# A change to a kernel

A Trainium2 kernel in Tile for eight cores. Each change is traced through the code before it is run; then its result is given, and at the end why.

## The inputs

From the reference program:

~~~python
D_MODEL = 1024
BATCH = 1
SEQ = 1024
DEPTH = 1
GLA_HEADS = 4
GLA_HEAD_K = 64
GLA_HEAD_V = 128
GLA_DK = GLA_HEADS * GLA_HEAD_K
GLA_DV = GLA_HEADS * GLA_HEAD_V
GLA_GATE_RANK = 16
GLA_GATE_TAU = 16.0
GLA_CHUNK = 64
GLA_NORM_EPS = 1e-5
RWKV_HEADS = 8
RWKV_HEAD = 64
RWKV_DIM = RWKV_HEADS * RWKV_HEAD
RWKV_DECAY_RANK = 64
RWKV_ICLR_RANK = 64
RWKV_GATE_RANK = 128
RWKV_GN_EPS = 64e-5
ATT_HEADS = 8
ATT_HEAD = 64
ATT_DIM = ATT_HEADS * ATT_HEAD
DILATED_PATTERNS = ((128, 1), (512, 4), (2048, 16))
ATT_BLOCK = 128
N_BRANCH = 3
FFN_HIDDEN = -(-8 * D_MODEL // (3 * 256)) * 256
LN_EPS = 1e-5
DEEPNORM_ALPHA = (2 * DEPTH) ** 0.25
DEEPNORM_BETA = (8 * DEPTH) ** -0.25
GLA_WIDTHS = (GLA_DK, GLA_DK, GLA_DV, GLA_GATE_RANK, GLA_DV)
RWKV_WIDTHS = (RWKV_DIM, RWKV_DIM, RWKV_DIM, RWKV_DECAY_RANK, RWKV_ICLR_RANK, RWKV_GATE_RANK)
ATT_WIDTHS = (ATT_DIM, ATT_DIM, ATT_DIM)
RWKV_IN = sum(RWKV_WIDTHS)
D_IN = sum(GROUP_WIDTHS)
_first_inputs = setup_float32
~~~

The reference program's inputs, by name, type and shape, before any split over the cores:

~~~text
x: bfloat16 [1, 1024, 1024]
c: bfloat16 [1, 1024]
w_ada: bfloat16 [1, 1024, 6144]
b_ada: bfloat16 [1, 6144]
w_in: bfloat16 [1, 1024, 7952]
gla_w_alpha: bfloat16 [1, 16, 256]
gla_b_alpha: bfloat16 [1, 256]
gla_norm_g: bfloat16 [1, 128]
rwkv_mu: bfloat16 [1, 1792]
rwkv_w0: bfloat16 [1, 512]
rwkv_w_up: bfloat16 [1, 64, 512]
rwkv_a0: bfloat16 [1, 512]
rwkv_a_up: bfloat16 [1, 64, 512]
rwkv_g_up: bfloat16 [1, 128, 512]
rwkv_k_k: bfloat16 [1, 512]
rwkv_k_a: bfloat16 [1, 512]
rwkv_r_k: bfloat16 [1, 8, 64]
rwkv_gn_g: bfloat16 [1, 512]
rwkv_gn_b: bfloat16 [1, 512]
w_branch: bfloat16 [1, 3, 512, 1024]
w_out: bfloat16 [1, 1024, 1024]
ln1_g: bfloat16 [1, 1024]
ln1_b: bfloat16 [1, 1024]
ffn_w1: bfloat16 [1, 1024, 5632]
ffn_w2: bfloat16 [1, 2816, 1024]
ln2_g: bfloat16 [1, 1024]
ln2_b: bfloat16 [1, 1024]
~~~

## The kernel

This version passes the check below. Parts that the changes do not touch are left out, as marked.

~~~python
import numpy as np
import ml_dtypes
import concourse.bass as bass
import concourse.tile as tile
from concourse import mybir
from concourse.libnrt import PhysicalAddress, get_dma_mask_from_physical, logical_to_physical_core_id
DEBUG = False
DBGN = []
BF = mybir.dt.bfloat16
F32 = mybir.dt.float32
ALU = mybir.AluOpType
ACT = mybir.ActivationFunctionType
AX = mybir.AxisListType
ET = mybir.EngineType
GROUPS = [list(range(8))]
ALPHA = 2.0 ** 0.25
C0 = float(np.exp(-0.5))
HEAD8 = ("core_a", "core_b", "hbm")
PAIR4 = ("core_a", "core_b")
R0 = 1552
A0 = 3344
G0 = 4880
def input_shard_spec():
    return {
        "gla_w_alpha": (None, None, PAIR4),
        "gla_b_alpha": (None, PAIR4),
        "rwkv_w0": (None, HEAD8),
        "rwkv_w_up": (None, None, HEAD8),
# ... lines 29 to 36 left out
def _bf(a):
    return np.asarray(a, np.float32).astype(ml_dtypes.bfloat16)
def _host_consts():
# ... lines 40 to 43 left out
    X = same & (j < i)
    I = same & (j <= i)
    L = same & (j > i)
# ... lines 47 to 65 left out
    def logn(dist):
        n = ((dist >= 0) & (dist <= 128)).astype(np.float32)
        n += (dist >= 0) & (dist <= 512) & (dist % 4 == 0)
        n += (dist >= 0) & (dist % 16 == 0)
        return np.where(n > 0, np.log(np.maximum(n, 1)), -30000.0)
    a = p[:, None]
    b = p[None, :]
    ms = np.concatenate([logn(128 * d + a - b) for d in range(7, -1, -1)], 1)
    am = ms
    t = np.arange(1024)
    al = np.stack(
        [np.stack([2.0 ** -(h + 1) * (t // 128) * 128, 2.0 ** -(h + 1) * (t % 128)]) for h in range(8)]
    )
    return _bf(small), _bf(am), _bf(al)
def kernel(tc, ins, outs):
    nc = tc.nc
    DBGN.clear()
    ins = {n: a[tuple(slice(None) for _ in a.shape)] for n, a in ins.items()}
    V, S, P, T = nc.vector, nc.scalar, nc.gpsimd, nc.tensor
    def dbg(name, ap):
        if DEBUG:
            d = nc.dram_tensor("dbg_" + name, list(ap.shape), ap.dtype, kind="Internal")
            nc.sync.dma_start(out=d[tuple(slice(None) for _ in ap.shape)], in_=ap)
            DBGN.append("dbg_" + name)
    small_np, am_np, al_np = _host_consts()
    small_d = nc.inline_tensor(small_np, "c_small")
    am_d = nc.inline_tensor(am_np, "c_am")
    al_d = nc.inline_tensor(al_np, "c_al")
    pid = nc.sync.partition_id()
    pidv = nc.vector.partition_id()
    wi = ins["w_in"][0].rearrange("(k p) n -> p k n", p=128)
    def mm(out, lhsT, rhs, start=True, stop=True):
        T.matmul(out, lhsT, rhs, start=start, stop=stop)
    from contextlib import ExitStack
    es = ExitStack()
    with es:
        cp = es.enter_context(tc.sbuf_pool(name="cp", bufs=1))
# ... lines 103 to 107 left out
        def pm(shape, dt=F32, tag="m", name="pm"):
            return ps.tile(shape, dt, tag=tag, bufs={"m": 1, "r": 2, "s": 2, "a": 2, "g": 1}[tag], name=name)
        KB = 1024
        def bt(off_kb, shape, name, dt=BF):
            return big.tile(shape, dt, offset=int(off_kb * KB), name=name)
        c2 = cp.tile([128, 8], BF, name="c2")
        nc.scalar.dma_start(out=c2[:], in_=ins["c"][0].rearrange("(k p) -> p k", p=128))
        csm = cp.tile([128, 384 + 512 + 256 + 384 + 64], BF, name="csm")
# ... lines 116 to 123 left out
        i64 = csm[:, 1536:1600]
        wav = ins["w_ada"][0].rearrange("(k p) n -> p k n", p=128)
        wada1 = bt(0, [128, 8, 256], "wada1")
        brow1 = cp.tile([1, 256], BF, name="brow1")
        brow2 = cp.tile([1, 512], BF, name="brow2")
        wada2 = bt(86, [128, 8, 512], "wada2")
        xb = bt(12, [128, 8, 1024], "xb")
        xv = ins["x"][0].rearrange("(t p) d -> p t d", p=128)
        wraw = bt(28, [128, 8, 192], "wraw")
        wO = bt(31, [128, 8, 320], "wO")
        wL = bt(42, [128, 8, 128], "wL")
        wQK = bt(44, [128, 8, 128], "wQK")
        wga = cp.tile([128, 8, 16], BF, name="wga")
        walpha = cp.tile([16, 64], BF, name="walpha")
        balpha = cp.tile([1, 64], BF, name="balpha")
        mub = cp.tile([128, 192], BF, name="mub")
        mucb = cp.tile([128, 2], BF, name="mucb")
        blk = cp.tile([128, 128], BF, name="blk")
        P.memset(blk[:], 0.0)
        wa0 = cp.tile([1, 128], BF, name="wa0")
        ln8 = cp.tile([8, 2, 128], BF, name="ln8")
        gup = cp.tile([128, 512], BF, name="gup")
        am = cp.tile([128, 1024], BF, name="am")
        QT = mix.tile([66, 1024], BF, name="QT")
        KT = mix.tile([66, 1024], BF, name="KT")
        P.memset(QT[64:66, :], 1.0)
        xo = row.tile([128, 1024], BF, name="xo")
        def bcast(src, n, name, pool=cp, eng=None):
            t_ = pool.tile([128, n], BF, name=name)
            (eng or nc.sync).dma_start(out=t_[:], in_=src.partition_broadcast(128))
            return t_
        ones = cp.tile([1, 128], BF, name="ones")
        P.memset(ones[:], 1.0)
        onec = cp.tile([128, 1], BF, name="onec")
        P.memset(onec[:], 1.0)
        nhalf = cp.tile([128, 8], F32, name="nhalf")
        P.memset(nhalf[:], -0.5)
        modm1 = cp.tile([128, 2], F32, name="modm1")
        cth = cp.tile([128, 8], F32, name="cth")
        S.activation(cth[:], c2[:], ACT.Tanh, scale=0.5)
        ct2 = cp.tile([128, 8], F32, name="ct2")
        V.scalar_tensor_tensor(out=ct2[:], in0=cth[:], scalar=1.0, in1=c2[:], op0=ALU.add, op1=ALU.mult)
        cT = cp.tile([128, 8], BF, name="cT")
        V.tensor_scalar(cT[:], ct2[:], 0.5, None, ALU.mult)
        def modpart(w, brow, n, out):
            pmod = pm([128, 8], name="pmod", tag="g")
            for b in range(n):
                for k in range(8):
                    mm(pmod[:, b:b + 1], w[:, k, 128 * b:128 * b + 128], cT[:, k:k + 1], start=(k == 0), stop=False)
                mm(pmod[:, b:b + 1], brow[:, 128 * b:128 * b + 128], ones[:, 0:1], start=False, stop=True)
            V.tensor_copy(out=out, in_=pmod[:, 0:n])
        def allgather(dst, src, pat, stream):
            with tc.collective(replica_groups=GROUPS, shared_outs=[dst], sems=1, stream=stream) as cc:
                (recv,) = cc.sems
                n = cc.remote_dma_broadcast_einops(dst, src, remote_sem=recv, repeat=pat)
                cc.wait_inc(recv, n, acquire=[dst])
        def alltoall(dst, src, stream):
            with tc.collective(replica_groups=GROUPS, shared_outs=[dst], sems=1, stream=stream) as cc:
                (recv,) = cc.sems
                n = cc.remote_dma_broadcast_einops(dst, src, remote_sem=recv, rearrange="R P S F -> S P R F")
                cc.wait_inc(recv, n, acquire=[dst])
        sy = nc.sync
        hp = pid // 2
        with tc.manual_schedule(engines={ET.SP}):
            sy.dma_start(out=wada1[:], in_=wav[:, :, bass.ds(pid * 256, 256)])
            sy.dma_start(out=brow1[:], in_=ins["b_ada"][:, bass.ds(pid * 256, 256)])
            sy.dma_start(out=xo[:], in_=ins["x"][0, bass.ds(pid * 128, 128), :])
            modpart(wada1, brow1, 2, modm1[:])
            for q in range(2):
                sy.dma_start(out=xb[:, 2 * q:2 * q + 2, :], in_=xv[:, 2 * q:2 * q + 2, :])
            V.tensor_copy(out=wL[0:1, 0, 0:1], in_=modm1[0:1, 0:1])
            sy.dma_start(out=wL[:], in_=wi[:, :, R0 + 1536:R0 + 1664])
            for q in range(3):
                sy.dma_start(out=wraw[:, :, 64 * q:64 * q + 64], in_=wi[:, :, bass.ds(pid * 64 + (R0 + 512 * q), 64)])
            for q in range(3):
                sy.dma_start(
                    out=mub[:, 64 * q:64 * q + 64],
                    in_=ins["rwkv_mu"][0, bass.ds(pid * 64 + 512 * q, 64)].partition_broadcast(128),
                )
            sy.dma_start(out=mucb[:, 0:1], in_=ins["rwkv_mu"][0, 1536:1664].rearrange("(p o) -> p o", o=1))
            sy.dma_start(out=mucb[:, 1:2], in_=ins["rwkv_mu"][0, 1664:1792].rearrange("(p o) -> p o", o=1))
            for q in range(2, 4):
                sy.dma_start(out=xb[:, 2 * q:2 * q + 2, :], in_=xv[:, 2 * q:2 * q + 2, :])
            sy.dma_start(out=csm[:, 128:1600], in_=small_d[:, 128:1600])
            sy.dma_start(out=blk[0:64, 0:64], in_=ins["rwkv_w_up"][0])
            sy.dma_start(out=blk[64:128, 64:128], in_=ins["rwkv_a_up"][0])
            sy.dma_start(out=wa0[:, 0:64], in_=ins["rwkv_w0"])
            sy.dma_start(out=wa0[:, 64:128], in_=ins["rwkv_a0"])
            kkb = bcast(ins["rwkv_k_k"][0], 64, "kkb")
            kab = bcast(ins["rwkv_k_a"][0], 64, "kab")
            rkb = bcast(ins["rwkv_r_k"][0, 0], 64, "rkb")
            gngb = bcast(ins["rwkv_gn_g"][0], 64, "gngb")
            gnbb = bcast(ins["rwkv_gn_b"][0], 64, "gnbb")
            sy.dma_start(out=wga[:], in_=wi[:, :, 1024:1040])
            sy.dma_start(out=walpha[:], in_=ins["gla_w_alpha"][0])
            sy.dma_start(out=balpha[:], in_=ins["gla_b_alpha"])
            sy.dma_start(out=wO[:, :, 64:128], in_=wi[:, :, bass.ds(pid * 64 + 512, 64)])
            sy.dma_start(out=wO[:, :, 128:192], in_=wi[:, :, bass.ds(pid * 64 + (A0 + 1024), 64)])
            sy.dma_start(out=wO[:, :, 192:256], in_=wi[:, :, bass.ds(hp * 64, 64)])
            sy.dma_start(out=wO[:, :, 256:320], in_=wi[:, :, bass.ds(hp * 64 + 256, 64)])
            sy.dma_start(out=wQK[:, :, 0:64], in_=wi[:, :, bass.ds(pid * 64 + A0, 64)])
            sy.dma_start(out=wQK[:, :, 64:128], in_=wi[:, :, bass.ds(pid * 64 + (A0 + 512), 64)])
            sy.dma_start(out=am[:], in_=am_d[:, :])
            sy.dma_start(out=KT[64:66, :], in_=al_d[bass.ds(pid, 1), :, :].rearrange("o r t -> (o r) t"))
            sy.dma_start(out=wada2[:], in_=wav[:, :, bass.ds(pid * 512 + 2048, 512)])
            sy.dma_start(out=brow2[:], in_=ins["b_ada"][:, bass.ds(pid * 512 + 2048, 512)])
            wglo = bt(102, [128, 8, 128], "wglo")
            sy.dma_start(out=wglo[:], in_=wi[:, :, R0 + 1664:R0 + 1792])
            sy.dma_start(out=gup[:], in_=ins["rwkv_g_up"][0])
            ngb = bcast(ins["gla_norm_g"][0], 128, "ngb")
            sy.dma_start(out=ln8[:, 0, :], in_=ins["ln1_g"][0].rearrange("(k p) -> k p", p=128))
            sy.dma_start(out=ln8[:, 1, :], in_=ins["ln1_b"][0].rearrange("(k p) -> k p", p=128))
            wgt = bt(94, [128, 8, 448], "wgt")
            for n in range(3):
                sy.dma_start(out=wgt[:, :, 128 * n:128 * n + 128], in_=wi[:, :, bass.ds(pid * 128 + (G0 + 1024 * n), 128)])
            sy.dma_start(out=wgt[:, :, 384:448], in_=wi[:, :, bass.ds(pid * 64 + 1040, 64)])
            wbr = bt(46, [128, 12, 1024], "wbr")
            for n in range(3):
                sy.dma_start(out=wbr[:, 4 * n:4 * n + 4, :], in_=ins["w_branch"][0, n].rearrange("(k p) d -> p k d", p=128))
            wo = bt(70, [128, 8, 1024], "wo")
            wov = ins["w_out"][0].rearrange("(k p) d -> p k d", p=128)
            for i_ in range(2):
                sy.dma_start(out=wo[:, 4 * i_:4 * i_ + 4, :], in_=wov[:, 4 * i_:4 * i_ + 4, :])
        def rsqrt(out, in_, n):
            P.tensor_tensor(out=out, in0=in_, in1=nhalf[:, 0:n], op=ALU.pow)
        mod1 = cp.tile([128, 8, 2], F32, name="mod1")
        allgather(mod1[:], modm1[:], "R p f -> S p R f", "mod1")
        mod1f = mod1[:].rearrange("p a b -> p (a b)")
        sh1 = mod1f[:, 0:8]
        sc1p = cp.tile([128, 8], F32, name="sc1p")
        uT = bt(104, [128, 8, 1026], "uT")
        P.memset(uT[:, :, 0:1], 0.0)
        uo = row.tile([128, 8, 130], BF, name="uo")
        plown = cp.tile([128, 128], BF, name="plown")
        def own_raw():
            px = pm([128, 8, 128], BF, tag="a", name="pxo")
            for k in range(8):
                T.transpose(px[:, k, :], xo[:, 128 * k:128 * k + 128], ident)
            V.tensor_copy(out=uo[:, :, 1:129], in_=px[:])
        def own_mod():
            for k in range(8):
                us = uo[:, k, 1:129]
                if k % 2 == 0:
                    V.tensor_scalar(us, us, sc1p[:, k:k + 1], sh1[:, k:k + 1], ALU.mult, ALU.add)
                else:
                    S.activation(us, us, ACT.Identity, bias=sh1[:, k:k + 1], scale=sc1p[:, k:k + 1])
            pl = pm([128, 128], name="pl", tag="m")
            for k in range(8):
                mm(pl[:], wL[:, k, :], uo[:, k, 1:129], start=(k == 0), stop=(k == 7))
            return pl
        def make_u(h):
            for t in range(4 * h, 4 * h + 4):
                px = pm([128, 8, 128], BF, tag="r" if t % 4 < 2 else "s", name="px")
                for k in range(8):
                    T.transpose(px[:, k, :], xb[:, t, 128 * k:128 * k + 128], ident)
                if t % 2 == 0:
                    V.tensor_copy(out=uT[:, :, 1 + 128 * t:129 + 128 * t], in_=px[:])
                else:
                    S.copy(uT[:, :, 1 + 128 * t:129 + 128 * t], px[:])
            if h == 0:
                V.tensor_scalar(sc1p[:], mod1f[:, 8:16], 1.0, None, ALU.add)
                pl = own_mod()
            for k in range(8):
                us = uT[:, k, 1 + 512 * h:513 + 512 * h]
                if k % 3 < 2:
                    V.tensor_scalar(us, us, sc1p[:, k:k + 1], sh1[:, k:k + 1], ALU.mult, ALU.add)
                else:
                    S.activation(us, us, ACT.Identity, bias=sh1[:, k:k + 1], scale=sc1p[:, k:k + 1])
            if h == 0:
                S.copy(plown[:], pl[:])
        def b4(ap):
            return ap.unsqueeze(1).to_broadcast([128, 4, ap.shape[-1]])
        me_off = {"_": 0}
        def me(shape, name, dt=BF, bufs=2):
            if name not in me_off:
                n = int(np.prod(shape[1:])) * (2 if dt == BF else 4)
                me_off[name] = me_off["_"]
                me_off["_"] += -(-n // 32) * 32 * bufs
                assert me_off["_"] <= 46 * KB
            return big.tile(shape, dt, name="me_" + name, tag="me_" + name, bufs=bufs, offset=me_off[name])
        def mt(shape, name, dt=BF, bufs=2):
            return mix.tile(shape, dt, name=name, bufs=bufs)
        EO = (slice(0, 64), slice(64, 128))
        yo = me([128, 8, 64], "yo", bufs=1)
        Ms = me([128, 9, 64], "Ms", bufs=1)
        pL = mix.tile([128, 1026], BF, name="pL")
        P.memset(pL[:, 0:1], 0.0)
        laT = mix.tile([128, 1024], BF, name="laT")
        ptr = mix.tile([128, 8, 192], BF, name="ptr")
        pto = mix.tile([128, 8, 320], BF, name="pto")
        pmu = bt(36, [128, 8, 192], "pmu")
        def lora():
            lt = mix.tile([128, 1024], BF, name="lt")
            V.tensor_scalar(lt[:], pL[:, 1:1025], muc[:, 2:3], None, ALU.mult)
            V.scalar_tensor_tensor(out=laT[:], in0=pL[:, 0:1024], scalar=muc[:, 0:1], in1=lt[:], op0=ALU.mult, op1=ALU.add)
            S.activation(laT[0:64, :], laT[0:64, :], ACT.Tanh)
        def comp():
            pga = pm([16, 1024], BF, name="pga", tag="g")
            for k in range(8):
                T.transpose(pga[:, 128 * k:128 * k + 128], wga[:, k, :], ident)
            wgaT = cp.tile([16, 1024], BF, name="wgaT")
            V.tensor_copy(out=wgaT[:], in_=pga[:])
            pz = pm([128, 8, 64], name="pz", tag="g")
            for k in range(8):
                mm(pz[:, k, :], wgaT[:, 128 * k:128 * k + 128], walpha[:])
            V.tensor_copy(out=wO[:, :, 0:64], in_=pz[:])
        def rkv(h):
            pps = []
            for t in (4 * h, 4 * h + 2):
                pp = pm([128, 2, 192], name="pp", tag="a")
                pps.append((t, pp))
                for i_ in range(2):
                    for k in range(8):
                        mm(pp[:, i_, :], uT[:, k, 1 + 128 * (t + i_):129 + 128 * (t + i_)], wraw[:, k, :], start=(k == 0), stop=(k == 7))
            pras = []
            for t, pp in pps:
                V.tensor_tensor(out=pmu[:, t:t + 2, :], in0=pp[:], in1=mub[:].unsqueeze(1).to_broadcast([128, 2, 192]), op=ALU.mult)
                pra = mix.tile([128, 2, 192], BF, name="pra", bufs=2)
                S.copy(pra[:], pp[:])
                pras.append(pra)
            for (t, _), pra in zip(pps, pras):
                p2 = pm([128, 2, 192], name="pp2", tag="m")
                for i_ in range(2):
                    mm(p2[:, i_, :], shm, pmu[:, t + i_, :], start=True, stop=(t + i_ == 0))
                    if t + i_:
                        mm(p2[:, i_, :], cor, pmu[:, t + i_ - 1, :], start=False, stop=True)
                V.tensor_tensor(out=ptr[:, t:t + 2, :], in0=p2[:], in1=pra[:], op=ALU.add)
        RW = []
        def prep(h):
# ... lines 353 to 391 left out
            def b2(ap):
                return ap.unsqueeze(2).to_broadcast([128, 4, 2, 64])
            RA = mt([128, 4, 4, 64], "RA")
            V.tensor_tensor(out=RA[:, :, 0:3:2, :], in0=b2(kkn[:]), in1=b2(ex[:, 0]), op=ALU.mult)
            V.tensor_tensor(out=RA[:, :, 1, :], in0=r, in1=ex[:, 1], op=ALU.mult)
            BK = mt([128, 4, 2, 64], "BK")
# ... lines 398 to 414 left out
            GB = mt([128, 4, 2, 64], "GB")
# ... lines 416 to 420 left out
            GK = mt([128, 4, 2, 64], "GK")
            V.tensor_tensor(out=GK[:], in0=gK[:].rearrange("p t (a b) -> p t a b", a=2), in1=mK.unsqueeze(1).to_broadcast([128, 4, 2, 64]), op=ALU.mult)
            BH = mt([128, 4, 2, 64], "BH")
# ... lines 424 to 428 left out
            G = mt([128, 4], "G", F32)
# ... lines 430 to 433 left out
        def bonus(h):
            d_ = RW[h]
            rkp = mt([128, 4, 64], "rkp", bufs=1)
            P.tensor_tensor(out=rkp[:], in0=d_["r"], in1=d_["bk"][:, :, 1, :], op=ALU.mult)
            P.tensor_tensor(out=rkp[:], in0=rkp[:], in1=b4(rkb[:]), op=ALU.mult)
            bon = mt([128, 4], "bon", F32)
            V.tensor_reduce(bon[:], rkp[:], AX.X, ALU.add)
            bv = mt([128, 4, 64], "bv")
            P.tensor_tensor(out=bv[:], in0=d_["v"], in1=bon[:].unsqueeze(2).to_broadcast([128, 4, 64]), op=ALU.mult)
            P.tensor_tensor(out=bv[:], in0=bv[:], in1=b4(gnbb[:]), op=ALU.add)
            d_["bv"] = bv
        def inverse(h):
            d_ = RW[h]
            GB = d_["GB"]
            LT = me([128, 6, 4, 64], "LT", bufs=2)
            V.tensor_tensor(out=LT[:, 0], in0=GB[:, :, 0, :], in1=b4(lvl[:, 0, :]), op=ALU.mult)
            XD = me([128, 2, 4, 64], "XD", bufs=4)
# ... lines 451 to 461 left out
            )
            pa = pm([128, 4, 64], name="pa", tag="rs"[h])
            for t in range(4):
                for e in range(2):
                    mm(pa[EO[e], t, :], d_["GK"][EO[e], t, 1, :], d_["vc"][EO[e], t, :])
            S.copy(d_["RA"][:, :, 3, :], pa[:])
            for s in range(1, 6):
                pzz = pm([128, 4, 64], name="pzz", tag="rs"[h])
                for t in range(4):
                    for e in range(2):
                        mm(pzz[EO[e], t, :], LT[EO[e], s, t, :], XD[EO[e], 1, t, :])
                Z = me([128, 4, 64], "Z", bufs=2)
                S.copy(Z[:], pzz[:])
                n_ = 2 if s < 5 else 1
                pXD = pm([128, 2, 4, 64], name="pXD", tag="rs"[h])
                for t in range(4):
                    for e in range(2):
                        mm(pXD[EO[e], 0, t, :], Z[EO[e], t, :], XD[EO[e], 0, t, :])
                        if n_ == 2:
                            mm(pXD[EO[e], 1, t, :], XD[EO[e], 0, t, :], Z[EO[e], t, :])
                XDn = me([128, 2, 4, 64], "XD", bufs=4)
                V.tensor_tensor(out=XDn[:, 0:n_], in0=pXD[:, 0:n_], in1=XD[:, 0:n_], op=ALU.add)
                XD = XDn
            X = XD[:, 0]
            d_["X"] = X
        def trans(h):
            d_ = RW[h]
            X, RA, GB, BH = d_["X"], d_["RA"], d_["GB"], d_["BH"]
            pw = pm([128, 4, 128], name="pw", tag="rs"[h])
            for t in range(4):
                for e in range(2):
                    mm(pw[EO[e], t, :], X[EO[e], t, :], RA[EO[e], t, 2:4, :])
            WU = me([128, 4, 2, 64], "WU", bufs=2)
            S.copy(WU[:], pw[:].rearrange("p t (a b) -> p t a b", a=2))
            pP = pm([128, 4, 64], name="pP", tag="rs"[h])
            for t in range(4):
                for e in range(2):
                    mm(pP[EO[e], t, :], WU[EO[e], t, 0, :], BH[EO[e], t, 0, :])
            PT = me([128, 4, 64], "PT", bufs=2)
            V.tensor_tensor(out=PT[:], in0=pP[:], in1=d_["dg"][:], op=ALU.add)
            d_.update(WU=WU, PT=PT)
        def chain(h):
            d_ = RW[h]
            WU, PT, GB, GK, BH, v, RA = (d_[n] for n in ("WU", "PT", "GB", "GK", "BH", "vc", "RA"))
            for t in range(4):
                for e in range(2):
                    c_ = 8 * h + 2 * t + e
                    if c_ == 15:
                        continue
                    o = EO[1 - e]
                    st = pm([128, 64], name="st", tag="rs"[h])
                    mm(st[o, :], BH[EO[e], t, 0, :], WU[EO[e], t, 1, :], start=True, stop=False)
                    mm(st[o, :], BH[EO[e], t, 1, :], v[EO[e], t, :], start=False, stop=(c_ == 0))
                    if c_ > 0:
                        mm(st[o, :], PT[EO[e], t, :], Ms[EO[e], c_ // 2, :], start=False, stop=True)
                    V.tensor_copy(out=Ms[o, (c_ + 1) // 2, :], in_=st[o, :])
            pF = pm([128, 4, 64], name="pF", tag="rs"[h])
            for t in range(4):
                for e in range(2):
                    mm(pF[EO[e], t, :], WU[EO[e], t, 0, :], GB[EO[e], t, 1, :], start=True, stop=False)
                    mm(pF[EO[e], t, :], RA[EO[e], t, 1, :], i64[EO[e]], start=False, stop=True)
            FT = me([128, 4, 64], "FT", bufs=2)
            S.copy(FT[:], pF[:])
            py = pm([128, 4, 64], name="py", tag="rs"[h])
            for t in range(4):
                for e in range(2):
                    c_ = 8 * h + 2 * t + e
                    mm(py[EO[e], t, :], GB[EO[e], t, 1, :], WU[EO[e], t, 1, :], start=True, stop=False)
                    mm(py[EO[e], t, :], GK[EO[e], t, 0, :], v[EO[e], t, :], start=False, stop=(c_ == 0))
                    if c_ > 0:
                        mm(py[EO[e], t, :], FT[EO[e], t, :], Ms[EO[e], c_ // 2, :], start=False, stop=True)
            ysq = me([128, 4, 64], "ysq", F32, bufs=1)
            S.activation(ysq[:], py[:], ACT.Square)
            ve = mt([128, 4], "ve", F32)
            V.tensor_reduce(ve[:], ysq[:], AX.X, ALU.add)
            V.tensor_scalar(ve[:], ve[:], 1.0 / 64, 64e-5, ALU.mult, ALU.add)
            rst = mt([128, 4], "rst", F32)
            rsqrt(rst[:], ve[:], 4)
            yv = me([128, 4, 64], "yv", BF, bufs=2)
            V.tensor_tensor(out=yv[:], in0=py[:], in1=rst[:].unsqueeze(2).to_broadcast([128, 4, 64]), op=ALU.mult)
            V.tensor_tensor(out=yv[:], in0=yv[:], in1=b4(gngb[:]), op=ALU.mult)
            V.tensor_tensor(out=yo[:, 4 * h:4 * h + 4, :], in0=yv[:], in1=d_["bv"][:], op=ALU.add)
        modm2 = cp.tile([128, 4], F32, name="modm2")
        modpart(wada2, brow2, 4, modm2[:])
        mod2 = cp.tile([128, 8, 4], F32, name="mod2")
        allgather(mod2[:], modm2[:], "R p f -> S p R f", "mod2")
        mod2f = mod2[:].rearrange("p a b -> p (a b)")
        def rt(shape, name, dt=BF):
            return row.tile(shape, dt, name=name)
        muc = cp.tile([128, 4], F32, name="muc")
        V.tensor_copy(out=muc[:, 0:2], in_=mucb[:])
        V.tensor_scalar(muc[:, 2:4], mucb[:], -1.0, 1.0, ALU.mult, ALU.add)
        kabn = cp.tile([128, 64], BF, name="kabn")
        V.tensor_scalar(kabn[:], kab[:], -1.0, None, ALU.mult)
        with tc.manual_schedule(engines={ET.PE, ET.DVE, ET.Activation}):
            own_raw()
            make_u(0)
            allgather(pL[:, 1:1025].rearrange("p (r f) -> p r f", r=8), plown[:], "R p f -> S p R f", "lora")
            rkv(0)
            lora()
            make_u(1)
            rkv(1)
        dbg("uT", uT[:, :, 0:1025])
        comp()
        for h in range(2):
            RW.append(prep(h))
            inverse(h)
            trans(h)
        dbg("ptr", ptr[:])
        chain_done = []
        bonus(0)
        chain(0)
        bonus(1)
        chain(1)
        dbg("yo", yo[:])
        ryt = rt([128, 8, 64], "ryt")
        alltoall(ryt[:], yo[:], "rwkv")
        V.tensor_scalar(wO[:, :, 192:256], wO[:, :, 192:256], 0.125, None, ALU.mult)
        V.tensor_scalar(wQK[:, :, 0:64], wQK[:, :, 0:64], 0.125, None, ALU.mult)
        for t in range(8):
            po_ = pm([128, 320], name="pp_o", tag="a" if t % 3 else "m")
            for k in range(8):
                mm(po_[:], uT[:, k, 1 + 128 * t:129 + 128 * t], wO[:, k, :], start=(k == 0), stop=False)
            mm(po_[:, 0:64], ones[:], balpha[:], start=False, stop=True)
            (S.copy if t % 2 else V.tensor_copy)(pto[:, t, :], po_[:])
        dbg("pto", pto[:])
        for h in range(2):
            pq = pm([128, 512], name="pq", tag="a")
            for k in range(8):
                mm(pq[:], wQK[:, k, :], uT[:, k, 1 + 512 * h:513 + 512 * h], start=(k == 0), stop=(k == 7))
            S.copy(QT[0:64, 512 * h:512 * h + 512], pq[0:64, :])
            V.tensor_copy(out=KT[0:64, 512 * h:512 * h + 512], in_=pq[64:128, :])
        V.tensor_copy(out=uo[:, :, 0:1], in_=uT[:, :, bass.ds(pidv * 128, 1)])
        dbg("mod1", mod1f)
        dbg("mod2", mod2f)
        go = me([128, 8, 64], "go", bufs=1)
        Ss = me([128, 9, 64], "Ss", bufs=1)
        na = me([128, 8, 64], "na", F32, bufs=1)
        z = pto[:, :, 0:64]
        V.scalar_tensor_tensor(out=na[:], in0=z, scalar=-1.0, in1=z, op0=ALU.mult, op1=ALU.min)
        S.activation(na[:], na[:], ACT.Exp)
        S.activation(na[:], na[:], ACT.Ln, bias=1.0)
        lga = me([128, 8, 64], "lga", bufs=1)
        V.scalar_tensor_tensor(out=lga[:], in0=z, scalar=0.0, in1=na[:], op0=ALU.min, op1=ALU.subtract)
        for h in range(2):
            hs = slice(4 * h, 4 * h + 4)
            gv, gq, gk = pto[:, hs, 64:128], pto[:, hs, 192:256], pto[:, hs, 256:320]
            lg = lga[:, hs, :]
            ge = me([128, 3, 4, 64], "ge", bufs=1)
            lgf = lg.rearrange("p a b -> p (a b)")
            pe = pm([128, 2, 256], name="pe2", tag="r")
            mm(pe[:, 0, :], tri[:, 1, :], lgf)
            mm(pe[:, 1, :], tri[:, 2, :], lgf)
            S.activation(ge[:, 0:2].rearrange("p a b c -> p a (b c)"), pe[:], ACT.Exp, scale=1.0 / 16)
            S.activation(ge[:, 2].rearrange("p b c -> p (b c)"), pe[:, 0, :], ACT.Exp, scale=-1.0 / 16)
            pg = pm([128, 8], name="pg2", tag="r")
            for t in range(4):
                for e in range(2):
                    mm(pg[EO[e], t:t + 1], lg[EO[e], t, :], onec[EO[e], :])
            Gg = mt([128, 4], "Gg", F32)
            S.activation(Gg[:], pg[:, 0:4], ACT.Exp, scale=1.0 / 16)
            dgg = me([128, 4, 64], "dgg", bufs=2)
            P.tensor_tensor(out=dgg[:], in0=b4(i64), in1=Gg[:].unsqueeze(2).to_broadcast([128, 4, 64]), op=ALU.mult)
            qk = me([128, 4, 2, 2, 64], "qk", bufs=1)
            def w2_(ap):
                return ap.unsqueeze(2).to_broadcast([128, 4, 2, 64])
            V.tensor_tensor(out=qk[:, :, 0], in0=w2_(gq), in1=w2_(ge[:, 0]), op=ALU.mult)
            V.tensor_tensor(out=qk[:, :, 1], in0=w2_(gk), in1=w2_(ge[:, 2]), op=ALU.mult)
            kh = me([128, 4, 64], "kh", bufs=2)
            P.tensor_tensor(out=kh[:], in0=gk, in1=ge[:, 1], op=ALU.mult)
            ptr_ = pm([128, 2, 512], BF, name="ptr_", tag="r")
            for t in range(4):
                for w in range(2):
                    T.transpose(ptr_[:, w, 128 * t:128 * t + 128], qk[:, t, w].rearrange("p a b -> p (a b)"), ident)
            qkT = me([128, 2, 512], "qkT", bufs=1)
            V.tensor_copy(out=qkT[:], in_=ptr_[:])
            pat = pm([128, 4, 64], name="pat", tag="r")
            aT = me([128, 4, 64], "aT", bufs=2)
            for t in range(4):
                for e in range(2):
                    sl = slice(128 * t + 64 * e, 128 * t + 64 * e + 64)
                    mm(pat[EO[e], t, :], qkT[EO[e], 1, sl], qkT[EO[e], 0, sl])
            V.tensor_tensor(out=aT[:], in0=pat[:], in1=b4(mB[:, 1, :]), op=ALU.mult)
            for t in range(4):
                for e in range(2):
                    c_ = 8 * h + 2 * t + e
# ... lines 648 to 670 left out
        P.tensor_copy(out=Va[:, :, 0:64], in_=pto[:, :, 128:192])
        for qh in range(2):
            pO = pm([128, 4, 66], name="pO", tag="m")
            for qb in range(4 * qh, 4 * qh + 4):
# ... lines 675 to 679 left out
                for b in range(nb):
                    w = min(512, n - 512 * b)
                    mo = 128 * (7 - qb) + 512 * b
                    pS = pm([128, 512], name="pS", tag="a")
                    mm(pS[:, 0:w], QT[:, qs], KT[:, 512 * b:512 * b + w])
                    V.tensor_tensor_reduce(
                        out=sm[:, 512 * b:512 * b + w], in0=pS[:, 0:w], in1=am[:, mo:mo + w], scale=1.0,
                        scalar=-1e30 if b == 0 else m2[:, 0:1], op0=ALU.add, op1=ALU.max, accum_out=m2[:, b:b + 1],
                    )
# ... lines 689 to 713 left out
        alltoall(rat[:], ao[:], "att")
        gsend = bt(86, [128, 8, 448], "gsend")
        for t in range(8):
            pgt = pm([128, 448], name="pgt", tag="s" if t in (3, 5, 7) else "g")
            for k in range(8):
                mm(pgt[:], uT[:, k, 1 + 128 * t:129 + 128 * t], wgt[:, k, :], start=(k == 0), stop=(k == 7))
            S.activation(gsend[:, t, :], pgt[:], ACT.Tanh, scale=0.5)
            V.scalar_tensor_tensor(out=gsend[:, t, 384:448], in0=gsend[:, t, 384:448], scalar=1.0, in1=pgt[:, 384:448], op0=ALU.add, op1=ALU.mult)
# ... lines 722 to 724 left out
        for k in range(8):
            mm(pgl[:, 0:129], wglo[:, k, :], uo[:, k, 0:129], start=(k == 0), stop=(k == 7))
        glp = rt([128, 130], "glp", F32)
        S.copy(glp[:, 0:129], pgl[:, 0:129])
# ... lines 729 to 734 left out
        pgu = pm([128, 512], name="pgu", tag="g")
        mm(pgu[:], sgl[:], gup[:])
        gT = rt([128, 512], "gT")
        V.tensor_copy(out=gT[:], in_=pgu[:])
        V.tensor_scalar(ngb[:], ngb[:], 0.5, None, ALU.mult)
        og = rt([128, 4, 128], "og")
        V.tensor_tensor(
            out=og[:].rearrange("p a (h c) -> p a h c", h=2),
            in0=gt[:, :, 384:448].rearrange("p (a h) c -> p a h c", h=2),
            in1=ngb[:].rearrange("p (h c) -> p h c", h=2).unsqueeze(1).to_broadcast([128, 4, 2, 64]),
            op=ALU.mult,
        )
        modb = cp.tile([128, 32], BF, name="modb")
        V.tensor_copy(out=modb[:], in_=mod2f)
        pln = pm([128, 16], BF, name="pln", tag="g")
        for a in range(2):
            T.transpose(pln[:, 8 * a:8 * a + 8], ln8[:, a, :], ident[0:8, 0:8])
        lnT = cp.tile([128, 16], F32, name="lnT")
        V.tensor_copy(out=lnT[:], in_=pln[:])
        s2p = cp.tile([128, 8], F32, name="s2p")
        V.tensor_scalar(s2p[:], mod2f[:, 16:24], 1.0, None, ALU.add)
        a2 = cp.tile([128, 8], F32, name="a2")
        V.tensor_tensor(out=a2[:], in0=lnT[:, 0:8], in1=s2p[:], op=ALU.mult)
        b2 = cp.tile([128, 8], F32, name="b2")
        V.tensor_tensor(out=b2[:], in0=lnT[:, 8:16], in1=s2p[:], op=ALU.mult)
        V.tensor_tensor(out=b2[:], in0=b2[:], in1=mod2f[:, 8:16], op=ALU.add)
        paced = []
        def load(out, in_):
            d_ = nc.sync.dma_start(out=out, in_=in_)
            if len(paced) >= 3:
                tc.add_manual_dep(
                    d_.ins, paced[-3].ins.name,
                    mybir.DependencyInfo(mybir.DependencyClass.Sync, mybir.DependencyReason.DATA), reason="paced loads",
                )
            paced.append(d_)
        mixs.close()
        late = es.enter_context(tc.sbuf_pool(name="late", bufs=1, reuse_waits="tile"))
        def lo(off, shape, name, dt=BF):
            return big.tile(shape, dt, name=name, offset=(104 + off) * KB)
        def lt_(shape, name, dt=BF):
            return late.tile(shape, dt, name=name)
        lnb = [None] * 4
        def lnload(q):
            nm = ("ln1_g", "ln1_b", "ln2_g", "ln2_b")[q]
            o_ = (116, 118, 102, None)[q]
            lnb[q] = bt(o_, [128, 1024], nm) if o_ else lt_([128, 1024], nm)
            load(lnb[q][:], ins[nm][0].partition_broadcast(128))
        w1 = []
        w1v = ins["ffn_w1"][0].rearrange("(k p) (g n) -> p k g n", p=128, g=2)
        for j, off in enumerate((86, 0, 16, None, None, 32)):
            w = 512 if j < 5 else 256
            t_ = bt(off, [128, 8, 2, w], f"w1_{j}") if off is not None else lt_([128, 8, 2, w], f"w1_{j}")
            for g in range(2):
                for i_ in range(2):
                    load(t_[:, 4 * i_:4 * i_ + 4, g, :], w1v[:, 4 * i_:4 * i_ + 4, g, 512 * j:512 * j + w])
            w1.append(t_)
            if j == 1:
                lnload(0)
                lnload(1)
        w2v = ins["ffn_w2"][0].rearrange("(k p) d -> p k d", p=128)
        w2a = bt(46, [128, 10, 1024], "w2a")
        w2b = bt(66, [128, 10, 1024], "w2b")
        w2c = bt(40, [128, 2, 1024], "w2c")
        for i_ in range(5):
            load(w2a[:, 2 * i_:2 * i_ + 2, :], w2v[:, 2 * i_:2 * i_ + 2, :])
        for i_ in range(5):
            load(w2b[:, 2 * i_:2 * i_ + 2, :], w2v[:, 10 + 2 * i_:12 + 2 * i_, :])
        load(w2c[:], w2v[:, 20:22, :])
        lnload(2)
        lnload(3)
        def w2s(kt):
            return w2a[:, kt, :] if kt < 10 else (w2b[:, kt - 10, :] if kt < 20 else w2c[:, kt - 20, :])
# ... lines 807 to 816 left out
        for n in (0, 1, 2):
# ... lines 818 to 821 left out
            for b in range(2):
                pj = pm([128, 512], name="pj", tag="s")
                for q in range(4):
                    mm(pj[:], oT[:, 4 * n + q, :], wbr[:, 4 * n + q, 512 * b:512 * b + 512], start=(q == 0), stop=(q == 3))
                V.scalar_tensor_tensor(
                    out=sn[:, n, 512 * b:512 * b + 512].rearrange("p (a c) -> p a c", a=4), in0=gt[:, 4 * b:4 * b + 4, 128 * n:128 * n + 128],
# ... lines 828 to 840 left out
        for b in range(2):
            pmT = pm([128, 4, 128], name="pmT", tag="r")
            for q in range(4):
                d0 = 128 * (4 * b + q)
                for i_, n in enumerate((0, 1, 2)):
                    mm(pmT[:, q, :], sn[:, n, d0:d0 + 128], ident, start=(i_ == 0), stop=(i_ == 2))
            S.activation(mT[:, 4 * b:4 * b + 4, :], pmT[:], ACT.Copy, scale=0.5)
        xr = lt_([128, 1024], "xr", F32)
        def ln_stats(src, nm):
            s6 = lt_([128, 2, 6], nm + "s6", F32)
            mv = lt_([128, 2], nm + "mv", F32)
            for b in range(2):
                V.bn_stats(s6[:, b, :], src[:, 512 * b:512 * b + 512])
            V.bn_aggr(mv[:], s6[:])
            ve = lt_([128, 1], nm + "ve", F32)
            V.tensor_scalar(ve[:], mv[:, 1:2], 1e-5, None, ALU.add)
            rs = lt_([128, 1], nm + "rs", F32)
            rsqrt(rs[:], ve[:], 1)
            return mv, rs
        for b in range(2):
            bs = slice(512 * b, 512 * b + 512)
            ph = pm([128, 512], name="ph", tag="s")
            for k in range(8):
                mm(ph[:], mT[:, k, :], wo[:, k, bs], start=(k == 0), stop=(k == 7))
            V.tensor_tensor(out=xr[:, bs], in0=ph[:], in1=gp[0][:, bs], op=ALU.mult)
            V.scalar_tensor_tensor(out=xr[:, bs], in0=xo[:, bs], scalar=ALPHA, in1=xr[:, bs], op0=ALU.mult, op1=ALU.add)
# ... lines 867 to 878 left out
        P.tensor_tensor(out=x1[:], in0=xn[:], in1=lnb[0][:], op=ALU.mult)
        P.tensor_tensor(out=x1[:], in0=x1[:], in1=lnb[1][:], op=ALU.add)
        dbg("x1", x1[:])
        hT = lo(4, [128, 22, 128], "hT")
        for j in range(6):
            nt = 4 if j < 5 else 2
            pgu_ = [pm([128, 4, 128], name=f"pgu{g}", tag="r" if g == 0 else "a") for g in range(2)]
            for g in range(2):
                for i_ in range(nt):
                    for k in range(8):
                        mm(pgu_[g][:, i_, :], w1[j][:, k, g, 128 * i_:128 * i_ + 128], u2T[:, k, :], start=(k == 0), stop=(k == 7))
            sg = big.tile([128, 4, 128], BF, name="sg", tag="sg", bufs=2, offset=114 * KB)
            S.activation(sg[:, 0:nt, :], pgu_[0][:, 0:nt, :], ACT.Silu)
            V.tensor_tensor(out=hT[:, 4 * j:4 * j + nt, :], in0=pgu_[1][:, 0:nt, :], in1=sg[:, 0:nt, :], op=ALU.mult)
        CH = ((0, 512, "s"), (512, 384, "s"), (896, 128, "m"))
        yps = [pm([128, w], name=f"yps{o_}", tag=tg) for o_, w, tg in CH]
        every = bt(0, [128, 8, 1024], "every")
        P.memset(every[:], 0.0)
        xr2 = xr
        s62 = lt_([128, 8, 6], "s62", F32)
        with tc.manual_schedule(engines={ET.PE}):
            for (o_, w, _), y_ in zip(CH, yps):
                for kt in range(22):
# ... lines 902 to 915 left out
        HV = (slice(0, 256), slice(256, 512), slice(512, 1024))
        for hv in HV:
            V.scalar_tensor_tensor(out=xr2[:, hv], in0=xr2[:, hv], scalar=mv2[:, 0:1], in1=lnb[2][:, hv], op0=ALU.subtract, op1=ALU.mult)
            V.scalar_tensor_tensor(out=yf[:, hv], in0=xr2[:, hv], scalar=rs2[:], in1=lnb[3][:, hv], op0=ALU.mult, op1=ALU.add)
        with tc.collective(replica_groups=GROUPS, shared_outs=[every[:]], sems=3, stream="out") as cc:
            for arm in tc.SwitchCoreId([ET.Pool], n=256):
                rank = arm.logical % 8
                phys = [logical_to_physical_core_id(arm.logical - rank + r_, arm.node_id_4, trn_type="TRN2") for r_ in range(8)]
                masks = [get_dma_mask_from_physical(p_, phys[0]) for p_ in phys]
                to = PhysicalAddress.from_phys(phys[0])
                for b in range(3):
                    cc.remote_dma(
                        every[:, rank, HV[b]], yf[:, HV[b]], remote_sem=cc.sems[b],
                        pid=to.pnc, routing_id=to.rid, dma_engine_mask=masks[rank],
                    )
                if rank == 0:
# ... lines 932 to 937 left out
~~~

## The check

Each version is built for the chip and then run in the instruction-level simulator with its race detector on. The run must end, and the outputs must be finite and agree with the reference within bounds. A version can fail by a data race, a semaphore race, a deadlock, NaN or inf, wrong values, a read of memory that it has not written, or a refusal by the build. The simulator fills memory that was never written with NaN and refuses most reads of bytes that still belong to an earlier tile. Tile gives a tile its slot at its first write; tiles of one tag take their slots in the order in which the code first writes them, while other ready work may be reordered; a deadlock over slots is found when the kernel is built. The race detector takes semaphore waits and drains, with what follows from them, as order. Queue order serves between TensorE's matmuls and transposes, except in the row-tile case below; on another engine it does not order a compute instruction's write after an earlier compute instruction's read, whatever the distance. It also counts as data races, when nothing orders them, two engines on one PSUM bank and 32-partition quadrant, reads included; two matmuls from different row tiles of one tiling mode into one bank and quadrant; and two Pool instructions in which different Q7 cores both read or both write the same 16 partitions, the cores being counted from each operand's start partition. A wait on an engine's compute instruction covers its earlier compute instructions. Most reads of SBUF or PSUM bytes last written under another tensor's name are refused, padding included.

## Change 1, to the kernel above

~~~diff
--- before.py
+++ after.py
@@ -214,36 +214,6 @@
             rkb = bcast(ins["rwkv_r_k"][0, 0], 64, "rkb")
             gngb = bcast(ins["rwkv_gn_g"][0], 64, "gngb")
             gnbb = bcast(ins["rwkv_gn_b"][0], 64, "gnbb")
-            sy.dma_start(out=wga[:], in_=wi[:, :, 1024:1040])
-            sy.dma_start(out=walpha[:], in_=ins["gla_w_alpha"][0])
-            sy.dma_start(out=balpha[:], in_=ins["gla_b_alpha"])
-            sy.dma_start(out=wO[:, :, 64:128], in_=wi[:, :, bass.ds(pid * 64 + 512, 64)])
-            sy.dma_start(out=wO[:, :, 128:192], in_=wi[:, :, bass.ds(pid * 64 + (A0 + 1024), 64)])
-            sy.dma_start(out=wO[:, :, 192:256], in_=wi[:, :, bass.ds(hp * 64, 64)])
-            sy.dma_start(out=wO[:, :, 256:320], in_=wi[:, :, bass.ds(hp * 64 + 256, 64)])
-            sy.dma_start(out=wQK[:, :, 0:64], in_=wi[:, :, bass.ds(pid * 64 + A0, 64)])
-            sy.dma_start(out=wQK[:, :, 64:128], in_=wi[:, :, bass.ds(pid * 64 + (A0 + 512), 64)])
-            sy.dma_start(out=am[:], in_=am_d[:, :])
-            sy.dma_start(out=KT[64:66, :], in_=al_d[bass.ds(pid, 1), :, :].rearrange("o r t -> (o r) t"))
-            sy.dma_start(out=wada2[:], in_=wav[:, :, bass.ds(pid * 512 + 2048, 512)])
-            sy.dma_start(out=brow2[:], in_=ins["b_ada"][:, bass.ds(pid * 512 + 2048, 512)])
-            wglo = bt(102, [128, 8, 128], "wglo")
-            sy.dma_start(out=wglo[:], in_=wi[:, :, R0 + 1664:R0 + 1792])
-            sy.dma_start(out=gup[:], in_=ins["rwkv_g_up"][0])
-            ngb = bcast(ins["gla_norm_g"][0], 128, "ngb")
-            sy.dma_start(out=ln8[:, 0, :], in_=ins["ln1_g"][0].rearrange("(k p) -> k p", p=128))
-            sy.dma_start(out=ln8[:, 1, :], in_=ins["ln1_b"][0].rearrange("(k p) -> k p", p=128))
-            wgt = bt(94, [128, 8, 448], "wgt")
-            for n in range(3):
-                sy.dma_start(out=wgt[:, :, 128 * n:128 * n + 128], in_=wi[:, :, bass.ds(pid * 128 + (G0 + 1024 * n), 128)])
-            sy.dma_start(out=wgt[:, :, 384:448], in_=wi[:, :, bass.ds(pid * 64 + 1040, 64)])
-            wbr = bt(46, [128, 12, 1024], "wbr")
-            for n in range(3):
-                sy.dma_start(out=wbr[:, 4 * n:4 * n + 4, :], in_=ins["w_branch"][0, n].rearrange("(k p) d -> p k d", p=128))
-            wo = bt(70, [128, 8, 1024], "wo")
-            wov = ins["w_out"][0].rearrange("(k p) d -> p k d", p=128)
-            for i_ in range(2):
-                sy.dma_start(out=wo[:, 4 * i_:4 * i_ + 4, :], in_=wov[:, 4 * i_:4 * i_ + 4, :])
         def rsqrt(out, in_, n):
             P.tensor_tensor(out=out, in0=in_, in1=nhalf[:, 0:n], op=ALU.pow)
         mod1 = cp.tile([128, 8, 2], F32, name="mod1")
@@ -541,11 +511,6 @@
             V.tensor_tensor(out=yv[:], in0=py[:], in1=rst[:].unsqueeze(2).to_broadcast([128, 4, 64]), op=ALU.mult)
             V.tensor_tensor(out=yv[:], in0=yv[:], in1=b4(gngb[:]), op=ALU.mult)
             V.tensor_tensor(out=yo[:, 4 * h:4 * h + 4, :], in0=yv[:], in1=d_["bv"][:], op=ALU.add)
-        modm2 = cp.tile([128, 4], F32, name="modm2")
-        modpart(wada2, brow2, 4, modm2[:])
-        mod2 = cp.tile([128, 8, 4], F32, name="mod2")
-        allgather(mod2[:], modm2[:], "R p f -> S p R f", "mod2")
-        mod2f = mod2[:].rearrange("p a b -> p (a b)")
         def rt(shape, name, dt=BF):
             return row.tile(shape, dt, name=name)
         muc = cp.tile([128, 4], F32, name="muc")
@@ -553,15 +518,54 @@
         V.tensor_scalar(muc[:, 2:4], mucb[:], -1.0, 1.0, ALU.mult, ALU.add)
         kabn = cp.tile([128, 64], BF, name="kabn")
         V.tensor_scalar(kabn[:], kab[:], -1.0, None, ALU.mult)
+        P.memset(pL[:, 0:1], 0.0)
         with tc.manual_schedule(engines={ET.PE, ET.DVE, ET.Activation}):
             own_raw()
             make_u(0)
-            allgather(pL[:, 1:1025].rearrange("p (r f) -> p r f", r=8), plown[:], "R p f -> S p R f", "lora")
+        allgather(pL[:, 1:1025].rearrange("p (r f) -> p r f", r=8), plown[:], "R p f -> S p R f", "lora")
+        P.tensor_copy(out=wga[0:1, 0, 0:1], in_=pL[0:1, 1:2])
+        with tc.manual_schedule(engines={ET.SP}):
+            sy.dma_start(out=wga[:], in_=wi[:, :, 1024:1040])
+            sy.dma_start(out=walpha[:], in_=ins["gla_w_alpha"][0])
+            sy.dma_start(out=balpha[:], in_=ins["gla_b_alpha"])
+            sy.dma_start(out=wO[:, :, 64:128], in_=wi[:, :, bass.ds(pid * 64 + 512, 64)])
+            sy.dma_start(out=wO[:, :, 128:192], in_=wi[:, :, bass.ds(pid * 64 + (A0 + 1024), 64)])
+            sy.dma_start(out=wO[:, :, 192:256], in_=wi[:, :, bass.ds(hp * 64, 64)])
+            sy.dma_start(out=wO[:, :, 256:320], in_=wi[:, :, bass.ds(hp * 64 + 256, 64)])
+            sy.dma_start(out=wQK[:, :, 0:64], in_=wi[:, :, bass.ds(pid * 64 + A0, 64)])
+            sy.dma_start(out=wQK[:, :, 64:128], in_=wi[:, :, bass.ds(pid * 64 + (A0 + 512), 64)])
+            sy.dma_start(out=am[:], in_=am_d[:, :])
+            sy.dma_start(out=KT[64:66, :], in_=al_d[bass.ds(pid, 1), :, :].rearrange("o r t -> (o r) t"))
+            sy.dma_start(out=wada2[:], in_=wav[:, :, bass.ds(pid * 512 + 2048, 512)])
+            sy.dma_start(out=brow2[:], in_=ins["b_ada"][:, bass.ds(pid * 512 + 2048, 512)])
+            wglo = bt(102, [128, 8, 128], "wglo")
+            sy.dma_start(out=wglo[:], in_=wi[:, :, R0 + 1664:R0 + 1792])
+            sy.dma_start(out=gup[:], in_=ins["rwkv_g_up"][0])
+            ngb = bcast(ins["gla_norm_g"][0], 128, "ngb")
+            sy.dma_start(out=ln8[:, 0, :], in_=ins["ln1_g"][0].rearrange("(k p) -> k p", p=128))
+            sy.dma_start(out=ln8[:, 1, :], in_=ins["ln1_b"][0].rearrange("(k p) -> k p", p=128))
+            wgt = bt(94, [128, 8, 448], "wgt")
+            for n in range(3):
+                sy.dma_start(out=wgt[:, :, 128 * n:128 * n + 128], in_=wi[:, :, bass.ds(pid * 128 + (G0 + 1024 * n), 128)])
+            sy.dma_start(out=wgt[:, :, 384:448], in_=wi[:, :, bass.ds(pid * 64 + 1040, 64)])
+            wbr = bt(46, [128, 12, 1024], "wbr")
+            for n in range(3):
+                sy.dma_start(out=wbr[:, 4 * n:4 * n + 4, :], in_=ins["w_branch"][0, n].rearrange("(k p) d -> p k d", p=128))
+            wo = bt(70, [128, 8, 1024], "wo")
+            wov = ins["w_out"][0].rearrange("(k p) d -> p k d", p=128)
+            for i_ in range(2):
+                sy.dma_start(out=wo[:, 4 * i_:4 * i_ + 4, :], in_=wov[:, 4 * i_:4 * i_ + 4, :])
+        with tc.manual_schedule(engines={ET.PE, ET.DVE, ET.Activation}):
             rkv(0)
-            lora()
             make_u(1)
             rkv(1)
+        lora()
         dbg("uT", uT[:, :, 0:1025])
+        modm2 = cp.tile([128, 4], F32, name="modm2")
+        modpart(wada2, brow2, 4, modm2[:])
+        mod2 = cp.tile([128, 8, 4], F32, name="mod2")
+        allgather(mod2[:], modm2[:], "R p f -> S p R f", "mod2")
+        mod2f = mod2[:].rearrange("p a b -> p (a b)")
         comp()
         for h in range(2):
             RW.append(prep(h))
~~~

### Trace

1. The hunks in order.
 - Hunk 1 cuts from the first SP block every load from `wga` to `wo`, including the `bt` tiles `wglo`, `wgt`, `wbr`, `wo` and `ngb`.
 - Hunk 2 cuts the second `modpart` (PSUM tag "g") and the "mod2" gather.
 - Hunk 3 adds a second `P.memset(pL[:, 0:1], 0.0)`, ends the manual block after `make_u(0)`, moves the "lora" gather outside, and adds `P.tensor_copy(out=wga[0:1, 0, 0:1], in_=pL[0:1, 1:2])`. It then places the cut loads in a new SP block, runs `rkv(0)`, `make_u(1)`, `rkv(1)` in a second manual block, and puts `lora()` and the mod2 part after it.

2. Hunk 1: does anything traced before the new block read the moved tiles? `own_raw` reads `xo` and `ident`. `make_u(0)` reads `xb`, `sc1p`, `mod1f`. `own_mod` reads `wL`. `xo`, `xb` tiles 0 to 7, `wL`, `wraw`, `mub`, `mucb`, `csm[:, 128:1600]`, `blk`, `wa0`, `kkb` to `gnbb` stay in the first block. `ident` comes from left-out lines before it, which the diff does not alter. `comp`, the reader of `wga` and `walpha`, is called later. No early read appears.

3. Python names: `wglo`, `ngb`, `wgt`, `wbr`, `wo` are bound in the new block; their printed uses (`pgl`, `og`, `pgt`, `pj`, `ph`) come afterwards. `sy`, `hp`, `pid`, `bcast` exist already. `rsqrt` still follows the first block at the same indentation.

4. Placement: does a moved tile now meet bytes of another? Offsets in KiB: `wO` 31 to 36, `pmu` 36 to 39, `wL` 42 to 44, `wQK` 44 to 46, `wbr` 46 to 70, `wo` 70 to 86, `wada2` 86 to 94, `wgt` 94 to 101, `wglo` 102 to 104, `uT` from 104. Tiles already live by then are `wada1` 0 to 4, `xb` 12 to 28, `wraw` 28 to 31, `wL` and `uT`. They are disjoint. The `me` tiles in the low area are first written in `inverse` or later, still after the new block. Nothing grows.

5. Hunk 2: is mod2 read before its new position? `mod2f` is printed in `dbg`, `modb`, `s2p`, `b2`, all later. `modpart(wada2, brow2, 4, modm2[:])` now follows the DMAs writing both operands. Tag "g" has one slot: the first `pmod`, then the second, then `pga`, `pz`. The second waits for `wada2`; `pga` waits for the copy into `modm2`, not for the mod2 gather. That chain has no return edge.

6. The second memset: bytes 0 and 1 of each `pL` row, zero again. Could it meet the remote writes? Those address `pL[:, 1:1025]`, bytes 2 to 2049, and the gather is traced after both memsets. Both memsets start at partition 0, so each Q7 core keeps its own 16 partitions; Tile records the write-after-write on the same bytes.

7. The gate copy: GpSimd reads SBUF and writes SBUF, one bf16 element on partition 0, legal for it. Who writes `pL[0:1, 1:2]`? Rank 0's piece of the gather, under `cc.wait_inc(recv, n, acquire=[dst])`, which makes `dst` written for later readers. The copy is such a reader. The following `sy.dma_start(out=wga[:], ...)` overwrites the element, and Tile makes a write after that write wait. All 8 by 16 columns are loaded, so the stray value does not survive to `comp`.

8. Does this gate close a ring? SP's `wga` load waits for the Pool copy; the copy waits for eight cores' `plown`; `plown` waits for `pl`, needing `wL`, `uo`, `mod1`, all fed by first-block DMAs and the mod1 gather. None needs a second-block load. Take a core: modm1 inside the first SP block, mod1 gather, `own_mod`, lora gather, copy, second SP block. Every core runs this order, so a slow core only delays others. Which engine issues the gather's sends is not printed, but each send reads `plown`, which needs no second-block load.

9. The split manual block: PSUM order stays `pxo` ("a"), `px` ("r", "s"), `pl` ("m"), then `pp` ("a" twice), `pp2` ("m"). `pp2` needs `pl` evacuated by `S.copy(plown[:], pl[:])`, which is the last line of `make_u(0)`. For h=0, t=0 reads `uT` columns 1 to 256; for h=1, t=6 reads up to 1024, after `make_u(1)`. No slot cycle.

10. `lora()` outside: it reads `pL[:, 1:1025]` after the gather and `pL[:, 0:1024]`, whose column 0 is memset. `muc` is set before. It writes `laT`, whose consumer is presumably `prep` (partly left out), called afterwards. Loss of the fixed order is covered by the tracked reads.

11. Weighing: no printed access lost its writer or its order, and arithmetic is unchanged. The riskiest new access is the Pool read of the gathered `pL`, closed by `cc.wait_inc(recv, n, acquire=[dst])`; the overwrite of `wga` is closed by the tracked write order. The forecast is a pass, with residual doubt over collective scheduling beside the manual SP block.

Verdict before the run: it passes the check (chance of passing: 83 in 100).

### Result

The version passed the check.

## Why change 1 passed

A near version read memory that it had not written, or went out of bounds:

~~~text
concourse.bass_interp.WorkerFailure: Worker process crashed during simulation: 2 (exit code 1), 3 (exit code 1), 4 (exit code 1), 6 (exit code 1), 7 (exit code 1)
Worker 2 raised RuntimeError: Attempt to read data for sbuf tensor wada2_120 (id: 11) accessed memory that's uninitialized
(The other workers' errors are in this exception's `raised`, and on stderr.)
~~~

From that version to this one:

~~~diff
--- before.py
+++ after.py
@@ -512,9 +512,4 @@
             V.tensor_tensor(out=yv[:], in0=yv[:], in1=b4(gngb[:]), op=ALU.mult)
             V.tensor_tensor(out=yo[:, 4 * h:4 * h + 4, :], in0=yv[:], in1=d_["bv"][:], op=ALU.add)
-        modm2 = cp.tile([128, 4], F32, name="modm2")
-        modpart(wada2, brow2, 4, modm2[:])
-        mod2 = cp.tile([128, 8, 4], F32, name="mod2")
-        allgather(mod2[:], modm2[:], "R p f -> S p R f", "mod2")
-        mod2f = mod2[:].rearrange("p a b -> p (a b)")
         def rt(shape, name, dt=BF):
             return row.tile(shape, dt, name=name)
@@ -563,8 +558,13 @@
         with tc.manual_schedule(engines={ET.PE, ET.DVE, ET.Activation}):
             rkv(0)
-            lora()
             make_u(1)
             rkv(1)
+        lora()
         dbg("uT", uT[:, :, 0:1025])
+        modm2 = cp.tile([128, 4], F32, name="modm2")
+        modpart(wada2, brow2, 4, modm2[:])
+        mod2 = cp.tile([128, 8, 4], F32, name="mod2")
+        allgather(mod2[:], modm2[:], "R p f -> S p R f", "mod2")
+        mod2f = mod2[:].rearrange("p a b -> p (a b)")
         comp()
         for h in range(2):
~~~

The easiest place to break was the use of `wada2`. The change moves its load, `sy.dma_start(out=wada2[:], ...)`, out of the first SP block to a point after the "lora" gather. `modpart(wada2, brow2, 4, modm2[:])` has to move with it, because Tile records a read-after-write only against a write already traced. In this version the call comes after `rkv(1)` and `lora()`, so both `wada2` and `brow2` have their loads ahead of it and the matmuls wait for them.

The near version kept `modpart` and the mod2 gather just after the `chain` definition, ahead of the moved load. Its matmuls then had no writer of `wada2` to wait for, and five workers stopped, worker 2 with "sbuf tensor wada2_120 ... uninitialized". The lines that differ are the five lines of the mod2 part, from `modm2` to `mod2f`, plus `lora()`, which does not read `wada2`.

The gate is safe too. `P.tensor_copy(out=wga[0:1, 0, 0:1], in_=pL[0:1, 1:2])` reads a buffer named in `acquire=[dst]`, so that read waits for the gather's count. The later load of `wga` waits for the copy and overwrites its element before `comp` reads it. `lora()` also reads `pL` after the gather, so it waits for the same count.

On a chip. No chip run of this version is shown, and a pass in the simulator leaves that open.

The trace in hindsight. The forecast was right. Step 5 decided it: it places `modpart(wada2, brow2, 4, modm2[:])` after the DMAs that write both operands, which is what the near version lacked. Step 7 closes the gate by the acquire.
Step 5's list, "one slot: the first `pmod`, then the second, then `pga`, `pz`", is true but not the whole list: tag "g" is also used by `pgt`, `pgu` and `pln`, among others, all later, so the conclusion stands.
Step 1's wording puts `ngb` among the `bt` tiles; `bcast` makes it in pool `cp`, and nothing in the trace rests on that.
Steps 2 (`ident`) and 10 (`prep`) rested on left-out lines. The pass settles the doubt about collective scheduling beside the SP block in the simulator only.

To carry over. When a load is moved later in a Tile kernel, check that every reader of that tile is still written after it in the code, since a read traced before its load does not wait for that load.
